# A change to a kernel

A Trainium2 kernel in Tile. Each change is traced through the code before it is run; then its result is given, and at the end why.

## The inputs

From the reference program:

~~~python
D_MODEL = 1024
BATCH = 1
SEQ = 256
DEPTH = 2
N_A = DEPTH // 2
N_B = DEPTH - N_A
CONV_W = 3
N_HEADS = 8
HEAD_DIM = D_MODEL // N_HEADS
BLOCK = 256
TOPK = 3
Q_CHUNK = 32
ROT_DIM = HEAD_DIM // 4
ROPE_THETA = 500000.0
MEM_LEN = 256
MEM_HEADS = 4
MEM_HEAD_DIM = D_MODEL // MEM_HEADS
D_FF = ((8 * D_MODEL + 3 * 256 - 1) // (3 * 256)) * 256
EPS = 1e-6
kernel_name = "yoco_shortconv_moba_hybrid"
_drawn_inputs = setup_inputs
def setup_inputs(seed: int = 0) -> dict:
    key = jax.random.key(seed)
    ks = jax.random.split(key, 24)
    f32 = jnp.float32
    def w(k, shape, fan_in):
        return jax.random.normal(k, shape, f32) * (fan_in ** -0.5)
    def gain(k, shape):
        return 1.0 + 0.02 * jax.random.normal(k, shape, f32)
    x = jax.random.normal(ks[0], (BATCH, SEQ, D_MODEL), f32)
    mem = jax.random.normal(ks[1], (BATCH, MEM_LEN, D_MODEL), f32)
    offset = jax.random.randint(ks[2], (BATCH, 1), 0, 8192, dtype=jnp.int32)
    positions = offset + jnp.arange(SEQ, dtype=jnp.int32)[None, :]
    return {
        "x": x,
        "mem": mem,
        "positions": positions,
        "norm_mix": gain(ks[3], (DEPTH, D_MODEL)),
        "norm_mem": gain(ks[4], (DEPTH, D_MODEL)),
        "norm_memkv": gain(ks[5], (DEPTH, D_MODEL)),
        "norm_ffn": gain(ks[6], (DEPTH, D_MODEL)),
        "norm_final": gain(ks[7], (D_MODEL,)),
        "conv_w_in": w(ks[8], (N_A, D_MODEL, 3 * D_MODEL), D_MODEL),
        "conv_w": w(ks[9], (N_A, CONV_W, D_MODEL), CONV_W),
        "conv_w_out": w(ks[10], (N_A, D_MODEL, D_MODEL), D_MODEL),
        "kv_norm": gain(ks[11], (D_MODEL,)),
        "w_kv": w(ks[12], (D_MODEL, 2 * D_MODEL), D_MODEL),
        "moba_w_q": w(ks[13], (N_B, D_MODEL, D_MODEL), D_MODEL),
        "moba_w_o": w(ks[14], (N_B, D_MODEL, D_MODEL), D_MODEL),
        "mem_w_q": w(ks[15], (DEPTH, D_MODEL, D_MODEL), D_MODEL),
        "mem_w_kv": w(ks[16], (DEPTH, D_MODEL, 2 * D_MODEL), D_MODEL),
        "mem_w_o": w(ks[17], (DEPTH, D_MODEL, D_MODEL), D_MODEL),
        "ffn_w_gu": w(ks[18], (DEPTH, D_MODEL, 2 * D_FF), D_MODEL),
        "ffn_w_down": w(ks[19], (DEPTH, D_FF, D_MODEL), D_FF),
    }
def setup_inputs(seed=0):
    import zlib
    import numpy as np
    out = dict(_drawn_inputs(seed))
    spreads = {}
    factors = {'norm_mem': 8.0, 'norm_memkv': 8.0, 'norm_ffn': 3.506, 'norm_final': 2.867, 'kv_norm': 8.0}
    for name, (base, spread) in spreads.items():
        noise = np.random.default_rng([zlib.crc32(name.encode()), seed]).standard_normal(out[name].shape)
        drawn = base * np.exp(spread * noise) if base else spread * noise
        out[name] = __import__('jax').numpy.asarray(drawn.astype(out[name].dtype))
    for name, factor in factors.items():
        out[name] = (out[name] * factor).astype(out[name].dtype)
    return out
~~~

## The kernel

This version passes the check below. Parts that the changes do not touch are left out, as marked.

~~~python
import math
from contextlib import ExitStack
import numpy as np
import concourse.bass as bass
import concourse.tile as tile
from concourse import mybir
from concourse._compat import with_exitstack
from concourse.masks import make_identity
F32 = mybir.dt.float32
F32R = mybir.dt.float32r
BF16 = mybir.dt.bfloat16
I32 = mybir.dt.int32
AF = mybir.ActivationFunctionType
OP = mybir.AluOpType
AX = mybir.AxisListType
P = 128
D = 1024
KD = D // P
T = 256
NH = 8
MH = 4
ROT = 32
HR = ROT // 2
DFF = 2816
NP = DFF // 256
EPS = 1e-6
MASKED = -1e30
LAG = 3
ROW_PAIRS = 2
RAWS = 5
WBUFS = 10
HALVES = 8
PAIRS = 4
SLACK = 100
COLD = 4700
HOLD = 300
AMPLE = 4
BANKWISE = 5
class Clock:
    COST = {"act": (50, 0.875), "dve": (67, 1.04), "pool": (460, 0.0)}
    def __init__(self):
        self.free = dict(pe=1300.0, act=0.0, dve=0.0, pool=0.0, dma=0.0)
        self.writes = {}
        self.last = 0.0
        self.table = None
    @property
    def now(self):
        return self.free["pe"]
    @staticmethod
    def span(ap):
        if ap.space == bass.MemoryType.PSUM:
            return ap.tensor.name, 0, 0
        return ap.tensor.name, ap.offset, ap.offset + sum(st * (n - 1) for st, n in ap.ap[1:])
    def ready(self, ap):
        name, a, b = self.span(ap)
        return max((t for c, d, t in self.writes.get(name, ()) if c <= b and a <= d), default=0.0)
    def note(self, engine, ns, outs, ins, latency=140):
        if engine == "pe" and self.now < COLD:
            ns *= 2
        start = max([self.free[engine]] + [self.ready(i) for i in ins])
        self.free[engine] = start + ns
        self.last = start + ns + latency
        for o in outs:
            name, a, b = self.span(o)
            kept = [w for w in self.writes.get(name, ()) if not (a <= w[0] and w[1] <= b)]
            self.writes[name] = kept + [(a, b, self.last)]
class Timed:
    def __init__(self, clock, name, engine):
        self.clock, self.name, self.engine = clock, name, engine
    def __getattr__(self, op):
        call = getattr(self.engine, op)
        def issue(out, *args, **kw):
            extra = [kw[k] for k in ("accum_out",) if kw.get(k) is not None]
            ins = [a for a in list(args) + list(kw.values()) if isinstance(a, bass.AP)]
            fixed, each = self.clock.COST[self.name]
            aps = sum(math.prod(a.shape[1:]) == 1 for a in ins)
            wide = max([math.prod(a.shape[1:]) for a in [out] + ins])
            for func in args:
                if func in (AF.Exp, AF.Silu, AF.Sin) and func != self.clock.table:
                    self.clock.table = func
                    fixed += 1280
            self.clock.note(self.name, fixed + each * wide + 80 * aps, [out] + extra,
                            [a for a in ins if not any(a is e for e in extra)])
            return call(out, *args, **kw)
        return issue
class Side:
    def __init__(self, clock, **free):
        self.clock = clock
        self.open = []
        self.free = free
        self.feed = None
    def start(self, gen):
        item = [0.0, gen, False, False, False]
        self.open.append(item)
        self.step(item, self.clock.last)
        return item
    def step(self, item, last=0.0):
# ... lines 98 to 100 left out
        try:
            self.clock.last = last
            pause = next(item[1])
            item[0] = self.clock.last if pause is None else self.clock.now + pause
            item[4] = pause == 0
        except StopIteration:
# ... lines 107 to 109 left out
    def poll(self):
        for item in sorted(self.open, key=lambda i: i[0]):
            if not item[2] and item[0] <= self.clock.now:
                self.step(item)
        soon = any(self.clock.now <= i[0] <= self.clock.now + HOLD for i in self.open)
        self.feed.pump(soon)
    def others(self, item=None):
        for other in list(self.open):
            if other is not item and not other[2]:
                self.step(other)
    def finish(self, item):
        while not item[2]:
            self.step(item)
            if not item[2] and item[4]:
                self.others(item)
    def hold(self, kind):
        while not self.free[kind]:
            yield 0
        self.free[kind] -= 1
    def grab(self, kind):
        while not self.free[kind]:
            self.others()
        self.free[kind] -= 1
    def give(self, kind):
        self.free[kind] += 1
class Feed:
    def __init__(self, clock, items, load, high, low):
        self.clock, self.items, self.load, self.high, self.low = clock, items, load, high, low
        self.loaded = self.highs = self.lows = self.taken = self.freed = 0
        self.raw, self.ready = {}, {}
        self.hooks = {}
        self.limit = 5
    def load_to(self, n):
        while self.loaded < min(n, self.limit, len(self.items)):
            for hook in self.hooks.pop(self.loaded, ()):
                hook()
            self.raw[self.loaded] = self.load(self.items[self.loaded])
            self.loaded += 1
    def next_high(self):
        n = self.highs
        assert n - self.freed < WBUFS
        self.clock.free["act"] = max(self.clock.free["act"], self.clock.now)
        self.load_to(n + 1)
        self.ready[n] = self.high(self.items[n], self.raw[n])
        self.highs += 1
    def next_low(self):
        n = self.lows
        self.low(self.items[n], self.raw.pop(n), *self.ready[n])
        self.lows += 1
        self.load_to(self.lows + RAWS)
    def pump(self, soon):
        if soon and self.lows - self.taken >= AMPLE:
            return
        now, free = self.clock.now, self.clock.free
        n = self.lows
        if n < self.highs and free["dve"] <= now + SLACK and self.clock.ready(self.ready[n][0]) <= now + SLACK:
            self.next_low()
        n = self.highs
        if n < self.loaded and n - self.freed < WBUFS and free["act"] <= now + SLACK:
            if self.clock.ready(self.raw[n]) <= now + SLACK:
                self.next_high()
    def split_next(self):
        self.next_high()
        self.next_low()
    def take(self, name):
        n = self.taken
        assert self.items[n]["name"] == name, (name, self.items[n]["name"])
        self.taken += 1
        while self.highs <= n:
            self.next_high()
        while self.lows <= n:
            self.next_low()
        return self.ready.pop(n)
    def free(self, n=1):
        self.freed += n
class Act:
    def __init__(self, side, units):
        self.side, self.units, self.jobs = side, units, {}
    def parts(self, k, c=slice(None)):
        return [self.units[k // 4][:, k % 4, r, c] for r in range(2)]
    def need(self, k, halves=(0, 1)):
        for h in halves:
            for key in ((h, k // 4), (h, ("head", k // 2))):
                for job in self.jobs.pop(key, ()):
                    self.side.finish(job)
    def add_job(self, h, g, job):
        self.jobs.setdefault((h, g), []).append(job)
@with_exitstack
def yoco_kernel(
    ctx: ExitStack,
    tc: tile.TileContext,
    x, mem, positions, norm_mix, norm_mem, norm_memkv, norm_ffn, norm_final,
    conv_w_in, conv_w, conv_w_out, kv_norm, w_kv, moba_w_q, moba_w_o,
    mem_w_q, mem_w_kv, mem_w_o, ffn_w_gu, ffn_w_down, out,
):
    nc = tc.nc
    inv_freq = [float(np.float32(500000.0 ** (-2.0 * i / ROT))) for i in range(HR)]
    const = ctx.enter_context(tc.tile_pool(name="const", bufs=1))
    raws = ctx.enter_context(tc.tile_pool(name="raws", bufs=RAWS))
    wts = ctx.enter_context(tc.tile_pool(name="wts", bufs=WBUFS))
    acts = ctx.enter_context(tc.tile_pool(name="acts", bufs=8))
    halves = ctx.enter_context(tc.tile_pool(name="halves", bufs=HALVES))
    gains = ctx.enter_context(tc.tile_pool(name="gains", bufs=1))
    small = ctx.enter_context(tc.tile_pool(name="small", bufs=4))
    pairs = ctx.enter_context(tc.tile_pool(name="pairs", bufs=PAIRS))
    feat = ctx.enter_context(tc.tile_pool(name="feat", bufs=2))
    ps_acc = ctx.enter_context(tc.tile_pool(name="ps_acc", bufs=4, space=bass.MemoryType.PSUM))
    ps_gu = ctx.enter_context(tc.tile_pool(name="ps_gu", bufs=2, space=bass.MemoryType.PSUM))
    ps_tp = ctx.enter_context(tc.tile_pool(name="ps_tp", bufs=2, space=bass.MemoryType.PSUM))
    ctx.enter_context(tc.manual_schedule())
    clock = Clock()
    vector, scalar, pool = (Timed(clock, n, e) for n, e in
                            (("dve", nc.vector), ("act", nc.scalar), ("pool", nc.gpsimd)))
    side = Side(clock, tp=2, gu=2, half=HALVES, pair=PAIRS)
    def acc_tile(name):
        return ps_acc.tile([P, 512], F32, tag="acc", name=name)
    def gu_tile(name):
        return ps_gu.tile([P, 2, T], F32, tag="gu", name=name)
    def tp_tile(name):
        return ps_tp.tile([P, 4, P], F32, tag="tp", name=name)
    def half_tile(name, shape=(P, 512)):
        side.grab("half")
        return held_half(name, shape)
    def held_half(name, shape=(P, 512)):
        return halves.tile(list(shape), F32, tag="half", name=name)
    def new_act(name):
        return Act(side, [acts.tile([P, 4, 2, T], F32R, tag="unit", name=f"{name}_{g}") for g in range(2)])
    def unit_f32(name, shape):
        return acts.tile(shape, F32, tag="unit", name=name)
    def tok(h):
        return slice(h * P, (h + 1) * P)
    def bank(b):
        return slice(b * 512, (b + 1) * 512)
    def mm(o, l, r, start, stop, ns):
        nc.tensor.matmul(o, l, r, start=start, stop=stop)
        clock.note("pe", ns, [o], [l, r], 200)
    def transpose(o, i):
        nc.tensor.transpose(o, i, ident[:i.shape[0], :i.shape[0]])
        clock.note("pe", 109, [o], [i], 200)
    def mm3(o, a, b, start, stop):
        ns = 0.4167 * math.prod(b[0].shape[1:]) + 2
        mm(o, a[0], b[1], start, False, ns)
        side.poll()
        mm(o, a[1], b[0], False, False, ns)
        side.poll()
        mm(o, a[0], b[0], False, stop, ns)
    def load(dst, src):
        nc.sync.dma_start(dst, src)
        clock.free["dma"] = max(clock.free["dma"], clock.now + 1100)
        clock.note("dma", 1.43 * math.prod(dst.shape[1:]), [dst], [], 900)
    def row_plan(name, w, c0, gain=None, pieces=1):
        return [dict(name=f"{name}_{k}", src=w[k * P:(k + 1) * P, c0:c0 + D], a=1, b=D,
                     gain=None if gain is None else (gain, k), pieces=pieces if k < 2 else 1) for k in range(KD)]
    def col_plan(name, w, c0):
        return [dict(name=f"{name}_{g}", src=w[g * 512:(g + 1) * 512, c0:c0 + T], a=4, b=T, gain=None, pieces=1)
                for g in range(2)]
    def load_chunk(it):
        raw = raws.tile([P, it["a"], it["b"]], F32, tag="raw", name=f"raw_{it['name']}")
        src = it["src"].rearrange("(a p) n -> p a n", p=P)
        n = it["b"] // it["pieces"]
        for i in range(it["pieces"]):
            load(raw[:, :, i * n:(i + 1) * n], src[:, :, i * n:(i + 1) * n])
        return raw
    def split(hi, lo, src):
        scalar.copy(hi, src)
        vector.tensor_sub(lo, src, hi)
    def chunk_pieces(it):
        n = it["b"] // it["pieces"]
        return [slice(i * n, (i + 1) * n) for i in range(it["pieces"])]
    def split_high(it, raw):
        hi = wts.tile([P, it["a"], it["b"]], F32R, tag="hi", name=f"hi_{it['name']}")
        lo = wts.tile([P, it["a"], it["b"]], F32R, tag="lo", name=f"lo_{it['name']}")
        for c in chunk_pieces(it):
            if it["gain"] is None:
                scalar.copy(hi[:, :, c], raw[:, :, c])
            else:
                scalar.activation(hi[:, :, c], raw[:, :, c], AF.Copy, scale=gain_col(*it["gain"]))
        return hi, lo
    def split_low(it, raw, hi, lo):
        for c in chunk_pieces(it):
            if it["gain"] is None:
                vector.tensor_sub(lo[:, :, c], raw[:, :, c], hi[:, :, c])
            else:
                vector.scalar_tensor_tensor(lo[:, :, c], raw[:, :, c], gain_col(*it["gain"]), hi[:, :, c],
                                            op0=OP.mult, op1=OP.subtract)
    def ffn_steps():
        steps, n = [], 0
        for jp in range(NP):
            steps.append(("gu", jp))
            while jp >= ROW_PAIRS and n < min(jp - 2, NP - LAG):
                steps.append(("down", n))
                n += 1
        return steps, list(range(n, NP))
    def ffn_plan(l):
        steps, last = ffn_steps()
        plan = []
        for kind, jp in steps + [("down", jp) for jp in last]:
            if kind == "gu":
                plan += col_plan(f"wg{l}_{jp}", ffn_w_gu[l], jp * T)
                plan += col_plan(f"wu{l}_{jp}", ffn_w_gu[l], DFF + jp * T)
            else:
                for k in (2 * jp, 2 * jp + 1):
                    plan.append(dict(name=f"wd{l}_{k}", src=ffn_w_down[l][k * P:(k + 1) * P, :], a=1, b=D,
                                     gain=None, pieces=1))
        return plan
    def q_plan(l):
        return [it for jp in range(4) for it in col_plan(f"mq{l}_{jp}", mem_w_q[l], jp * T)]
# ... lines 317 to 325 left out
    plan += q_plan(1) + row_plan("mo1", mem_w_o[1], 0) + ffn_plan(1)
    feed = side.feed = Feed(clock, plan, load_chunk, split_high, split_low)
    def mm_rows(acc, act, k, h, w, b, start, stop):
        act.need(k, (h,))
        mm3(acc, act.parts(k, tok(h)), [r[:, 0, bank(b)] for r in w], start, stop)
        side.poll()
    def mm_cols(acc, act, w, j):
        for k in range(KD):
            act.need(k)
            x_both = act.units[k // 4][:, k % 4].rearrange("p r t -> p (r t)")
            hi, lo = (r[:, k % 4, j * P:(j + 1) * P] for r in w[k // 4])
            mm(acc.rearrange("p r t -> p (r t)"), hi, x_both, k == 0, False, 0.4167 * 2 * T + 2)
            side.poll()
            mm(acc[:, 0, :], lo, act.parts(k)[0], False, k == KD - 1, 0.4167 * T + 2)
            side.poll()
    def col_sum(acc, t):
        scalar.copy(t, acc[:, 1, :])
        yield
        vector.tensor_add(t, t, acc[:, 0, :])
        yield
    STRAIGHT = [(0, k, b) for k in range(KD) for b in range(2)] + \
        [(1, k, b) for k in range(BANKWISE) for b in range(2)] + \
        [(1, k, b) for b in range(2) for k in range(BANKWISE, KD)]
    LATE = [(0, k, b) for k in range(6) for b in range(2)] + [(1, k, b) for k in range(2) for b in range(2)] + \
# ... lines 350 to 352 left out
    def proj_rows(act, name, done, order=STRAIGHT):
        chunks, accs = {}, {}
        for h, k, b in order:
            if (h, b) not in accs:
                accs[h, b] = acc_tile(f"acc_{name}_{h}_{b}")
            if k not in chunks:
                chunks[k] = feed.take(f"{name}_{k}")
            if h == 1 and b == 1:
                feed.free()
            mm_rows(accs[h, b], act, k, h, chunks[k], b, k == 0, k == KD - 1)
            if k == KD - 1:
                done(h, b, accs[h, b])
# ... lines 365 to 381 left out
    def split_steps(hi, lo, pt, kind="tp"):
        scalar.copy(hi, pt)
        yield
        vector.tensor_sub(lo, pt, hi)
        side.give(kind)
        yield
    def square_half(src, ss, b):
        junk = small.tile([P, 512], BF16, tag="junk", name="junk", bufs=2)
        scalar.activation(junk[:, :src.shape[1]], src, AF.Square, accum_out=ss[:, b:b + 1])
    def rstd_from(ss, rs):
        part = small.tile([P, 1], F32, tag="msp", name="msp")
        vector.tensor_scalar(part, ss[:, 0:1], 1.0 / D, EPS, op0=OP.mult, op1=OP.add)
        ms = small.tile([P, 1], F32, tag="ms", name="ms")
        vector.tensor_scalar(ms, ss[:, 1:2], 1.0 / D, part, op0=OP.mult, op1=OP.add)
        pool.tensor_tensor(rs, ms, neg_half, op=OP.pow)
    def load_gain(vec, name):
        g = gains.tile([P, D], F32, tag="gain", name=name)
        load(g, bass.AP(tensor=vec.tensor, offset=vec.offset, ap=[[0, P], [1, D]]))
        return g
    def keep(dst, acc, scale, b):
        if b == 0:
            scalar.activation(dst, acc, AF.Copy, scale=scale)
        else:
            vector.tensor_scalar(dst, acc, scale, None, op0=OP.mult)
    ident = const.tile([P, P], F32, name="ident")
    make_identity(nc, ident)
    neg_half = const.tile([P, 1], F32, name="neg_half")
    nc.gpsimd.memset(neg_half, -0.5)
    ones = const.tile([P, P], F32, name="ones")
    nc.gpsimd.memset(ones, 1.0)
    m_rs = const.tile([P, 2], F32, name="m_rs")
    m_rsb = const.tile([P, T], F32, name="m_rsb")
    g_cols = const.tile([P, 2, 7 * KD], F32, name="g_cols")
    GAINS = {"memkv0": (0, 0), "memkv1": (0, 1), "mem0": (1, 0), "mem1": (1, 1), "kv": (1, 2), "mix1": (1, 3)}
    def gain_col(name, k):
        t, i = GAINS[name]
        return g_cols[:, t, i * KD + k:i * KD + k + 1]
    def load_mem(h):
        ms = []
        for b in range(2):
            m = half_tile(f"m_{h}_{b}")
            load(m, mem[0, tok(h), bank(b)])
            ms.append(m)
        return ms
    def load_rows(n, vecs, name):
        r = half_tile(name)
        at = 0
        for v in vecs:
            v = v.rearrange("a (j p) -> (a j) p", p=P) if len(v.shape) == 2 else v.rearrange("(j p) -> j p", p=P)
            nc.sync.dma_start(r[at:at + v.shape[0], :P], v)
            at += v.shape[0]
        return r[:at, :P]
    m0, m1 = [None, None], [None, None]
    def load_start(b):
        for h, m in enumerate((m0, m1)):
            m[b] = half_tile(f"m_{h}_{b}")
            load(m[b], mem[0, tok(h), bank(b)])
    load_start(0)
    g_rows0 = load_rows(16, [norm_memkv], "g_rows0")
    mT0 = new_act("mT0")
    feed.load_to(2)
    load_start(1)
    feed.load_to(RAWS)
    warm = acc_tile("warm")
    def warm_up(n):
        for _ in range(n):
            transpose(warm[:, :P], ident)
    warm_up(10)
    def cols_from_rows(t, rows):
        pt = tp_tile("pt_g")
        transpose(pt[:, 0, :rows.shape[0]], rows)
        vector.tensor_copy(g_cols[:, t, :rows.shape[0]], pt[:, 0, :rows.shape[0]])
    def start_transpose(i):
        h, g = divmod(i, 2)
        pt = tp_tile("pt_m")
        for j in range(4):
            transpose(pt[:, j, :], (m0, m1)[h][g][:, j * P:(j + 1) * P])
        return pt
    def start_split(i, pt):
        h, g = divmod(i, 2)
        u = mT0.units[g]
        split(u[:, :, 0, tok(h)], u[:, :, 1, tok(h)], pt)
    pt0 = start_transpose(0)
    cols_ps = acc_tile("cols_ps")
    transpose(cols_ps[:, :16], g_rows0)
    side.give("half")
    vector.tensor_copy(g_cols[:, 0, :16], cols_ps[:, :16])
    start_split(0, pt0)
    start_split(2, start_transpose(2))
    feed.split_next()
    warm_up(6)
    def turn_rest():
        for i in (1, 3):
            while clock.ready(m0[1] if i == 1 else m1[1]) > clock.now:
                yield 100
            yield from turn_parts((m0, m1)[i // 2][1], mT0, i // 2, 1)
    rest_job = side.start(turn_rest())
    for h in range(2):
        mT0.add_job(h, 1, rest_job)
    def mem_rstd(ms, h):
        ss = small.tile([P, 2], F32, tag="ss", name="ss")
        for b in range(2):
            square_half(ms[b], ss, b)
        yield
        rstd_from(ss, m_rs[:, h:h + 1])
    def start_rstd():
        yield 9000
        yield from mem_rstd(m0, 0)
        yield
        yield from mem_rstd(m1, 1)
        side.finish(rest_job)
        for _ in range(4):
            side.give("half")
        yield 3000
        yield from side.hold("tp")
        pb = tp_tile("pb_rs")
        for h in range(2):
            diag = small.tile([P, P], F32, tag="diag", name="diag", bufs=1)
            vector.tensor_scalar(diag, ident, m_rs[:, h:h + 1], None, op0=OP.mult)
            yield
            mm(pb[:, h, :], ones, diag, True, True, 218)
            yield
        vector.tensor_copy(m_rsb, pb[:, :2, :].rearrange("p a b -> p (a b)"))
        side.give("tp")
    rstd_job = side.start(start_rstd())
    def mem_keys(name, mT, wait, ready=None):
        kT = Act(side, [])
        accs = [acc_tile(f"acc_{name}_{b}") for b in range(4)]
        def bank_done(b):
            yield wait[b]
            yield from side.hold("half")
            k_sb = held_half("k_sb", (P, 2, T))
            vector.tensor_mul(k_sb, accs[b].rearrange("p (a t) -> p a t", a=2),
                                 m_rsb[:, None, :].to_broadcast([P, 2, T]))
            yield
            u, j0 = kT.units[b // 2], 2 * (b % 2)
            scalar.copy(u[:, j0:j0 + 2, 0, :], k_sb)
            yield
            vector.tensor_sub(u[:, j0:j0 + 2, 1, :], k_sb, u[:, j0:j0 + 2, 0, :])
            side.give("half")
        def step(k, w, j, passes=((0, 0), (0, 1), (1, 0))):
            acc = accs[j // 2][:, (j % 2) * T:(j % 2 + 1) * T]
            mT.need(k)
            x = mT.parts(k)
            for a, b in passes:
                mm(acc, w[a][:, 0, j * P:(j + 1) * P], x[b], k == a == b == 0 and j % 2 == 0,
                   k == KD - 1 and a == 1 and j % 2 == 1, 0.4167 * T + 2)
                side.poll()
        for k in range(KD - 2):
            w = feed.take(f"{name}_{k}")
            if k == 0:
                for j0 in (0, 4):
                    for one in ((0, 0), (0, 1), (1, 0)):
                        for j in range(j0, j0 + 4):
                            step(k, w, j, (one,))
                feed.free()
                continue
            for j in range(KD):
                if j == KD - 1:
                    feed.free()
                step(k, w, j)
        ws = [feed.take(f"{name}_{k}") for k in (KD - 2, KD - 1)]
        for b in range(4):
            for i in range(2):
                for j in (2 * b, 2 * b + 1):
                    step(KD - 2 + i, ws[i], j)
            if ready is not None:
                side.finish(ready)
            if b % 2 == 0:
                kT.units.append(acts.tile([P, 4, 2, T], F32R, tag="unit", name=f"{name}_u{b // 2}"))
            kT.add_job(b % 2, b // 2, side.start(bank_done(b)))
        feed.free(2)
        return kT
    def mem_values(name, mT):
        vs = [acts.tile([P, 2, D], F32R, tag="unit", name=f"{name}_{h}") for h in range(2)]
        def keep_parts(h, b, acc):
            hi, lo = (vs[h][:, r, bank(b)] for r in range(2))
            scalar.activation(hi, acc, AF.Copy, scale=m_rs[:, h:h + 1])
            yield
            vector.scalar_tensor_tensor(lo, acc, m_rs[:, h:h + 1], hi, op0=OP.mult, op1=OP.subtract)
        jobs = []
        proj_rows(mT, name, lambda h, b, acc: jobs.append(side.start(keep_parts(h, b, acc))))
        return vs, jobs
    x_sb = const.tile([P, 2, D], F32, name="x_sb")
    stats, rstd = {}, {}
    def squares(h, b):
        if b == 0:
            stats[h] = small.tile([P, 2], F32, tag="ss", name="ss")
        square_half(x_sb[:, h, bank(b)], stats[h], b)
        if b == 1:
            yield
            rstd[h] = small.tile([P, 1], F32, tag="rs", name="rs")
            rstd_from(stats[h], rstd[h])
            yield
    class Plain:
        def __init__(self, name, gain=None):
            self.act = None
            self.name, self.gain = name, gain
        def fill(self, h, b):
            if self.act is None:
                self.act = new_act(self.name)
            def run():
                yield
                yield from turn_parts(x_sb[:, h, bank(b)], self.act, h, b, self.gain)
                yield from squares(h, b)
            self.act.add_job(h, b, side.start(run()))
    class Normed:
        def __init__(self, name, vec):
            self.act = None
            self.name, self.vec = name, vec
        def load_gain(self):
            self.gain = load_gain(self.vec, f"g_{self.name}")
        def fill(self, h, b):
            if self.act is None:
                self.act = new_act(self.name)
            if b == 0:
                self.first = side.start(self.square_first(h))
            else:
                job = side.start(self.run(h, self.first))
                for g in range(2):
                    self.act.add_job(h, g, job)
        def square_first(self, h):
            yield
            yield from squares(h, 0)
        def run(self, h, first):
            yield
            side.finish(first)
            yield from squares(h, 1)
            hns = []
            for g in range(2):
                yield from side.hold("half")
                hn = held_half("hn")
                vector.scalar_tensor_tensor(hn, x_sb[:, h, bank(g)], rstd[h], self.gain[:, bank(g)],
                                               op0=OP.mult, op1=OP.mult)
                hns.append(hn)
            yield
            for g in range(2):
                yield from turn_parts(hns[g], self.act, h, g)
                side.give("half")
    def residual(into):
        def done(h, b, acc):
            xs = x_sb[:, h, bank(b)]
            vector.tensor_add(xs, xs, acc)
            into.fill(h, b)
        return done
    in_mix = Normed("mix0", norm_mix[0])
    cs = const.tile([P, 2, 2, ROT], F32, name="cs")
    causal = const.tile([P, P], F32, name="causal")
    cw = const.tile([P, 3 * KD], F32, name="cw")
    def tables():
        nc.gpsimd.memset(causal, 0.0)
        nc.gpsimd.affine_select(out=causal, in_=causal, compare_op=OP.is_ge, fill=MASKED, base=0,
                                pattern=[[-1, P]], channel_multiplier=1)
        freq = const.tile([P, HR], F32, name="freq")
        for i in range(HR):
            nc.gpsimd.memset(freq[:, i:i + 1], inv_freq[i])
        g_rows1 = load_rows(32, [norm_mem, kv_norm, norm_mix[1]], "g_rows1")
        cw_rows = load_rows(3 * KD, [conv_w[0]], "cw_rows")
        pos_i = const.tile([P, 2], I32, name="pos_i")
        with nc.allow_non_contiguous_dma(reason="256 positions"):
            nc.sync.dma_start(pos_i, positions[0].rearrange("(h p) -> p h", p=P))
        yield 12000
        yield from side.hold("tp")
        pt = tp_tile("pt_c")
        transpose(pt[:, 0, :32], g_rows1)
        transpose(pt[:, 1, :3 * KD], cw_rows)
        side.give("half")
        side.give("half")
        yield
        vector.tensor_copy(g_cols[:, 1, :32], pt[:, 0, :32])
        vector.tensor_copy(cw, pt[:, 1, :3 * KD])
        side.give("tp")
        yield 25000
        pos_f = const.tile([P, 2], F32, name="pos_f")
        vector.tensor_copy(pos_f, pos_i)
        ang = const.tile([P, 2, HR], F32, name="ang")
        for h in range(2):
            vector.tensor_scalar(ang[:, h, :], freq, pos_f[:, h:h + 1], None, op0=OP.mult)
        turns = const.tile([P, 2, HR], F32, name="turns")
        magic = 1.5 * 2.0 ** 23
        vector.tensor_scalar(turns, ang, 1.0 / (2.0 * math.pi), magic, op0=OP.mult, op1=OP.add)
        yield
        vector.tensor_scalar(turns, turns, magic, None, op0=OP.subtract)
        rest = 2.0 * math.pi
        for bits in (5, 16, 24, 60):
            part = math.floor(rest * 2.0 ** bits) / 2.0 ** bits
            rest -= part
            vector.scalar_tensor_tensor(ang, turns, -part, ang, op0=OP.mult, op1=OP.add)
            yield
        lim = 3.1415925
        vector.tensor_scalar(ang, ang, lim, -lim, op0=OP.min, op1=OP.max)
        yield
        cosang = const.tile([P, 2, HR], F32, name="cosang")
        vector.scalar_tensor_tensor(cosang, ang, -1.0, ang, op0=OP.mult, op1=OP.max)
        vector.tensor_scalar(cosang, cosang, -1.0, math.pi / 2, op0=OP.mult, op1=OP.add)
        yield
        for i in range(2):
            scalar.activation(cs[:, :, 1, i * HR:(i + 1) * HR], ang, AF.Sin)
            scalar.activation(cs[:, :, 0, i * HR:(i + 1) * HR], cosang, AF.Sin)
        yield
    def start_x():
        in_mix.load_gain()
        for h in range(2):
            for b in range(2):
                load(x_sb[:, h, bank(b)], x[0, tok(h), bank(b)])
        def norm_x():
            while clock.ready(x_sb[:, 0, bank(0)]) > clock.now:
                yield 200
            for h in range(2):
                for b in range(2):
                    in_mix.fill(h, b)
                    yield 500
        x_job.append(side.start(norm_x()))
    x_job = []
    feed.hooks[5] = [start_x]
    feed.hooks[12] = [lambda: side.start(tables())]
    feed.limit = len(plan)
    feed.load_to(feed.lows + RAWS)
    memk0 = mem_keys("memk0", mT0, (1, 3000, 6000, 9000), rstd_job)
    def short_conv(act, into):
        yT = new_act("yT")
        def gate_sum(acc, c):
            yield from col_sum(acc, c)
            side.give("gu")
        def conv(j, acc, pieces, jobs):
            z, u = pieces
            yield from col_sum(acc, u)
            side.give("gu")
            side.finish(jobs[0])
            vector.tensor_mul(z, z, u)
            yield
            y = u
            scalar.activation(y, z, AF.Copy, scale=cw[:, 2 * KD + j:2 * KD + j + 1])
            yield
            for i in (1, 2):
                tap = cw[:, (2 - i) * KD + j:(2 - i) * KD + j + 1]
                vector.scalar_tensor_tensor(y[:, i:], z[:, :T - i], tap, y[:, i:], op0=OP.mult, op1=OP.add)
            yield
        def out_gate(j, acc, pieces, jobs):
            b = feat.tile([P, T], F32, tag="f2", name="b_sb")
            yield from col_sum(acc, b)
            side.finish(jobs[1])
            y = pieces[1]
            vector.tensor_mul(y, y, b)
            yield
            u = yT.units[j // 4]
            scalar.copy(u[:, j % 4, 0, :], y)
            yield
            vector.tensor_sub(u[:, j % 4, 1, :], y, u[:, j % 4, 0, :])
            yield
        for jp in range(4):
            wc, wu, wb = ([feed.take(f"{name}_{jp}_{g}") for g in range(2)] for name in ("wc", "wu", "wb"))
            for jj in range(2):
                j = 2 * jp + jj
                pieces = [feat.tile([P, T], F32, tag=f"f{i}", name=f"conv{i}") for i in range(2)]
                jobs = []
                for i, w in enumerate((wc, wu)):
                    side.grab("gu")
                    cu = gu_tile("cu")
                    mm_cols(cu, act, w, jj)
                    if jj:
                        feed.free(2)
                    jobs.append(side.start(gate_sum(cu, pieces[i]) if i == 0 else conv(j, cu, pieces, jobs)))
                pb = acc_tile("pb").rearrange("p (r t) -> p r t", r=2)
                mm_cols(pb, act, wb, jj)
                if jj:
                    feed.free(2)
                job = side.start(out_gate(j, pb, pieces, jobs))
                for h in range(2):
                    yT.add_job(h, j // 4, job)
        proj_rows(yT, "cout", residual(into))
    def softmax(s, p, scale, minus):
        mx = small.tile([P, 2], F32, tag="mx", name="mx")
        vector.tensor_reduce(mx, s, axis=AX.X, op=OP.max)
        nb = small.tile([P, 2], F32, tag="nb", name="nb")
        if isinstance(minus, float):
# ... lines 758 to 761 left out
        sums = small.tile([P, 2], F32, tag="sums", name="sums")
# ... lines 763 to 768 left out
        ri = small.tile([P, 2], F32, tag="ri", name="ri")
# ... lines 770 to 773 left out
    def mem_attention(l, kT, values, src, into):
# ... lines 775 to 777 left out
        sc = small.tile([P, 2, 2], F32, tag="sc", name="sc", bufs=1)
        def scales():
            for h in range(2):
                for i, f in enumerate((1.0 / 16.0, -1.0 / 16.0)):
                    vector.tensor_scalar(sc[:, i, h:h + 1], rstd[h], f, None, op0=OP.mult)
            yield
        def q_part(acc, q, dt):
            t = feat.tile([P, T], F32, tag=f"f{dt}", name="q_sb")
            yield from col_sum(acc, t)
            scalar.copy(q[:, dt, 0, :], t)
            yield
            vector.tensor_sub(q[:, dt, 1, :], t, q[:, dt, 0, :])
            yield
        def attend(n, q, q_jobs):
            yield
            for job in q_jobs:
                while not job[2]:
                    yield 0
            yield from side.hold("gu")
# ... lines 797 to 814 left out
            pT = pairs.tile([P, 2, 2, T], F32R, tag="pair", name="pT")
            yield
            yield from split_steps(pT[:, :, 0, :], pT[:, :, 1, :], pt.rearrange("p (m h) t -> p m (h t)", m=2))
            for job in v_jobs:
                side.finish(job)
            yield from side.hold("tp")
            po = tp_tile("po").rearrange("p (d h) t -> p d (h t)", d=2)
# ... lines 822 to 831 left out
        for jp in range(4):
            w = [feed.take(f"mq{l}_{jp}_{g}") for g in range(2)]
            side.grab("pair")
            q = pairs.tile([P, 2, 2, T], F32R, tag="pair", name="q")
            q_jobs = []
            for dt in range(2):
                acc = acc_tile("q_acc").rearrange("p (r t) -> p r t", r=2)
                mm_cols(acc, act, w, dt)
                if jp == dt == 0:
                    side.start(scales())
                q_jobs.append(side.start(q_part(acc, q, dt)))
            feed.free(2)
            job = side.start(attend(jp, q, q_jobs))
            for h in range(2):
                oT.add_job(h, ("head", jp), job)
        proj_rows(oT, f"mo{l}", residual(into), LATE)
    def swiglu(l, src, done, fine_end=False, at_end=None):
        act = src.act
        guT = Act(side, [])
        def unit_of(j):
            if j // 4 == len(guT.units):
                guT.units.append(acts.tile([P, 4, 2, T], F32R, tag="unit", name=f"guT{l}_{j // 4}"))
            return guT.units[j // 4], j % 4
        def gu_w(jp):
            return [[feed.take(f"{name}{l}_{jp}_{g}") for g in range(2)] for name in ("wg", "wu")]
        def silu(src):
            sg = feat.tile([P, T], F32, tag="f0", name="sg")
            scalar.activation(sg, src, AF.Silu)
            return sg
        def times(sg, up):
            gg = feat.tile([P, T], F32, tag="f1", name="gg")
            vector.tensor_mul(gg, up, sg)
            return gg
# ... lines 865 to 874 left out
            def turn():
                sg = silu(gu[:, 0, :])
                yield
                gg = times(sg, gu[:, 1, :])
                side.give("gu")
                yield
                yield from side.hold("tp")
                pt = tp_tile("pt_g")
                for i in range(2):
                    transpose(pt[:, i, :], gg[:, i * P:(i + 1) * P])
                yield
                yield from split_steps(u[:, j0:j0 + 2, 0, tok(h)], u[:, j0:j0 + 2, 1, tok(h)], pt[:, :2, :])
            guT.add_job(h, jp // 2, side.start(turn()))
        def gate_up(jp):
            w = gu_w(jp)
            for jj in range(2):
                u, j = unit_of(2 * jp + jj)
                pieces = [feat.tile([P, T], F32, tag=f"f{i}", name=f"gu_sb{i}") for i in range(2)]
                gate = None
                for part in range(2):
# ... lines 895 to 897 left out
                    if jj:
                        feed.free(2)
                    if part == 0:
                        gate = side.start(gate_steps(gu, pieces[0]))
# ... lines 902 to 905 left out
        def gate_steps(gu, g):
            yield from col_sum(gu, g)
            side.give("gu")
            scalar.activation(g, g, AF.Silu)
            yield
        def up_steps(gu, pieces, gate, hi, lo):
            yield from col_sum(gu, pieces[1])
            side.give("gu")
            side.finish(gate)
            g, up = pieces
            vector.tensor_mul(up, up, g)
            yield
            scalar.copy(hi, up)
            yield
            vector.tensor_sub(lo, up, hi)
            yield
        def down_w(jp):
            return [feed.take(f"wd{l}_{2 * jp + i}") for i in range(2)]
        def down(jp, w, h, b, acc=None, c=(0, 512), first=0, end=NP - 1):
            for i in range(2):
                k = 2 * jp + i
                guT.need(k, (h,))
                mm3(accs[h][b][:, c[0]:c[1]] if acc is None else acc, guT.parts(k, tok(h)),
                    [r[:, 0, b * 512 + c[0]:b * 512 + c[1]] for r in w[i]],
                    k == 2 * first, k == 2 * end + 1)
                side.poll()
        first = [gu_w(jp) for jp in range(ROW_PAIRS)]
        for h in range(2):
            for jp in range(ROW_PAIRS):
                gate_up_rows(jp, first[jp], h)
                if h == 1:
                    feed.free(4)
        accs = [[acc_tile(f"ff{l}_{h}_{b}") for b in range(2)] for h in range(2)]
        steps, last = ffn_steps()
        for kind, jp in steps[ROW_PAIRS:]:
            if kind == "gu":
                gate_up(jp)
            else:
                w = down_w(jp)
                for h in range(2):
                    for b in range(2):
                        if h == b == 1:
                            feed.free(2)
                        down(jp, w, h, b)
        if at_end is not None:
            at_end()
        ws = {jp: down_w(jp) for jp in last}
        for h in range(2):
            for b in range(2):
# ... lines 955 to 966 left out
                else:
                    for jp in last:
                        if h == b == 1:
                            feed.free(2)
                        down(jp, ws[jp], h, b)
                    done(h, b, accs[h][b])
    def moba(src, into):
# ... lines 974 to 979 left out
        def turned(dst, key):
            def turn(h, b, acc, r):
# ... lines 982 to 984 left out
                t = small.tile([P, 2, 4, ROT], F32, tag="rope", name="rope", bufs=1)
                for i in range(2):
                    vector.tensor_mul(t[:, i], v[:, :, :ROT], cs[:, h, i:i + 1, :].to_broadcast([P, 4, ROT]))
                vector.tensor_sub(v[:, :, :HR], t[:, 0, :, :HR], t[:, 1, :, HR:])
                vector.tensor_add(v[:, :, HR:ROT], t[:, 0, :, HR:], t[:, 1, :, :HR])
                yield
                yield from side.hold("tp")
# ... lines 992 to 1002 left out
            def done(h, b, acc):
                turning[key, h, b] = side.start(turn(h, b, acc, half_tile("r")))
            return done
        def attend(h, hp, oT):
            m = (h + 1) * P
            for hh in range(h + 1):
                for key in "qk":
                    side.finish(turning[key, hh, hp // 2])
            yield from side.hold("gu")
            s = gu_tile("s1")
# ... lines 1013 to 1032 left out
            yield
            while any((hh, hp // 2) not in v_jobs for hh in range(h + 1)):
                yield 200
            yield from side.hold("tp")
# ... lines 1037 to 1049 left out
        def mem_bank(g):
            mT1.units.append(acts.tile([P, 4, 2, T], F32R, tag="unit", name=f"mT1_{g}"))
            def turn_mem(h):
                yield 2000 * h
                yield from turn_parts(m_rows[h][g], mT1, h, g)
                side.give("half")
            for h in range(2):
                mT1.add_job(h, g, side.start(turn_mem(h)))
        mem_bank(0)
        oT = new_act("oT_moba")
        def attend_all():
            yield 1500
            for h in range(2):
                for hp in range(4):
                    attending[h, hp] = side.start(attend(h, hp, oT))
                    yield 4000
        every = side.start(attend_all())
        v_jobs = {}
        def keep_v(h, b, acc):
            keep(v_sb[:, h, bank(b)], acc, rstd[h], b)
            v_jobs[h, b] = True
        proj_rows(act, "v1", keep_v)
        mem_bank(1)
        memk1 = mem_keys("memk1", mT1, (1, 1, 3000, 6000))
        side.finish(every)
        for job in attending.values():
            side.finish(job)
        proj_rows(oT, "o1", residual(into))
        return memk1, mT1
    fin = {}
    def finish(h, b, acc, c=(0, 512)):
        g = fin["gain"]
        cols = slice(b * 512 + c[0], b * 512 + c[1])
        end = cols.stop == D
        xs = x_sb[:, h, cols]
        vector.tensor_add(xs, xs, acc)
        junk = small.tile([P, 512], BF16, tag="junk", name="junk", bufs=2)
        sq = small.tile([P, 1], F32, tag="sq", name="sq")
        scalar.activation(junk[:, :xs.shape[1]], xs, AF.Square, accum_out=sq)
        ms = small.tile([P, 1], F32, tag="ms", name="ms")
        vector.tensor_scalar(ms, sq, 1.0 / D, EPS if b == 0 else fin["ms"], op0=OP.mult, op1=OP.add)
        fin["ms"] = ms
        if b == 0:
            fin["y"] = half_tile("y0")
            vector.tensor_mul(fin["y"], xs, g[:, cols])
        if end:
            rs = small.tile([P, 1], F32, tag="rs", name="rs")
            pool.tensor_tensor(rs, ms, neg_half, op=OP.pow)
            y0 = fin["y"]
            scalar.activation(y0, y0, AF.Copy, scale=rs)
            nc.scalar.dma_start(out[0, tok(h), bank(0)], y0)
            y1 = half_tile("y1")
            vector.scalar_tensor_tensor(y1, x_sb[:, h, bank(1)], rs, g[:, bank(1)], op0=OP.mult, op1=OP.mult)
            nc.sync.dma_start(out[0, tok(h), bank(1)], y1)
    in_mem0, in_mem1, in_moba = Plain("mem0", "mem0"), Plain("mem1", "mem1"), Plain("moba")
    in_ffn0, in_ffn1 = Normed("ffn0", norm_ffn[0]), Normed("ffn1", norm_ffn[1])
    side.finish(x_job[0])
    short_conv(in_mix.act, in_mem0)
    memv0 = mem_values("memv0", mT0)
    mem_attention(0, memk0, memv0, in_mem0, in_ffn0)
    swiglu(0, in_ffn0, residual(in_moba))
    memk1, mT1 = moba(in_moba, in_mem1)
    memv1 = mem_values("memv1", mT1)
    mem_attention(1, memk1, memv1, in_mem1, in_ffn1)
    swiglu(1, in_ffn1, finish, fine_end=True, at_end=lambda: fin.update(gain=load_gain(norm_final, "g_final")))
_INS = ["x", "mem", "positions", "norm_mix", "norm_mem", "norm_memkv", "norm_ffn", "norm_final",
        "conv_w_in", "conv_w", "conv_w_out", "kv_norm", "w_kv", "moba_w_q", "moba_w_o",
        "mem_w_q", "mem_w_kv", "mem_w_o", "ffn_w_gu", "ffn_w_down"]
def kernel(**inputs):
    import concourse.bacc as bacc
    from concourse.bass_utils import run_bass_kernel_spmd
    nc = bacc.Bacc("TRN2", target_bir_lowering=False, num_devices=1, dynamic_dma_scratch_size=1024)
    arrays, args = {}, []
    for name in _INS:
        a = np.ascontiguousarray(inputs[name])
        arrays[f"in_{name}_dram"] = a
        args.append(nc.dram_tensor(f"in_{name}_dram", a.shape, mybir.dt.from_np(a.dtype), kind="ExternalInput").ap())
    args.append(nc.dram_tensor("out_dram", (1, T, D), F32, kind="ExternalOutput").ap())
    with tile.TileContext(nc) as tc:
        yoco_kernel(tc, *args)
    r = run_bass_kernel_spmd(nc, [arrays], core_ids=[0])
    return r.results[0]["out_dram"]
~~~

## The check

Each version is built for the chip and then run in the instruction-level simulator with its race detector on. The run must end, and the outputs must be finite and agree with the reference within bounds. A version can fail by a data race, a semaphore race, a deadlock, NaN or inf, wrong values, a read of memory that it has not written, or a refusal by the build. The simulator fills memory that was never written with NaN and refuses most reads of bytes that still belong to an earlier tile. Tile gives a tile its slot at its first write; tiles of one tag take their slots in the order in which the code first writes them, while other ready work may be reordered; a deadlock over slots is found when the kernel is built.

## Change 1, to the kernel above

~~~diff
--- before.py
+++ after.py
@@ -485,7 +485,7 @@
         yield
         rstd_from(ss, m_rs[:, h:h + 1])
     def start_rstd():
-        yield 9000
+        yield 14000
         yield from mem_rstd(m0, 0)
         yield
         yield from mem_rstd(m1, 1)
@@ -693,8 +693,8 @@
                     yield 500
         x_job.append(side.start(norm_x()))
     x_job = []
-    feed.hooks[5] = [start_x]
-    feed.hooks[12] = [lambda: side.start(tables())]
+    feed.hooks[6] = [start_x]
+    feed.hooks[15] = [lambda: side.start(tables())]
     feed.limit = len(plan)
     feed.load_to(feed.lows + RAWS)
     memk0 = mem_keys("memk0", mT0, (1, 3000, 6000, 9000), rstd_job)
~~~

### Trace

1. Hunks in order.
 - `yield 9000` becomes `yield 14000` in `start_rstd`. This delays the squares of `m0`/`m1` (tag `half`), `m_rs`, the `tp` tile `pb_rs`, and `m_rsb`.
 - Hook 5 becomes 6: `start_x` (gain tile, four `x_sb` loads, `norm_x`) fires one chunk load later.
 - Hook 12 becomes 15: `tables()` (`causal`, `g_cols[:, 1]`, `cw`, `cs`, two `half` tiles, one `tp`) fires three chunk loads later.

2. Does the later `start_rstd` let `m_rsb` be read early? `mem_keys(..., rstd_job)` runs `if ready is not None: side.finish(ready)` before the first `bank_done` starts, so every step through `vector.tensor_copy(m_rsb, ...)` is issued before `vector.tensor_mul(k_sb, ..., m_rsb...)`. `memv0` reads `m_rs` later still. Closed by that `finish`.

3. Do `half` slots run out? Starting at 8, five are grabbed for m and `g_rows0`, and one is given back, leaving 4. The x norms hold at most 4 through `side.hold`; `tables` takes 2 through `grab`, which steps the other jobs until a slot is given. The four m slots come back after 14000. While `start_rstd` waits its item is pausable, and `others()` steps it regardless of time. No cycle is seen.

4. Can `x_job[0]` be missing? Hook 6 needs `load_to(7)`, so lows = 2. At the hunk, lows = 1 and `load_to(6)` loads items 0..5 only. Inside `mem_keys`, `feed.take("memk0_1")` forces lows to 2, so hook 6 fires there at the latest. `x_job` and `in_mix` exist by then, and `side.finish(x_job[0])` comes after. `load_gain` precedes `norm_x`. This closes.

5. Is `cw` written before its first read? The writer is `vector.tensor_copy(cw, pt[:, 1, :3 * KD])` in `tables`, after `yield 12000`, a `tp` hold, two transposes and one more yield. The reader is `scalar.activation(y, z, AF.Copy, scale=cw[:, 2 * KD + j:...])` in `conv`. No job handle of `tables` is kept: the hook is `lambda: side.start(tables())`, and `short_conv` finishes only `jobs[0]`. The order rests on the clock alone, so it has to be counted.

6. DMA clock: it starts at 2400. m pieces take 732 each and chunks 1464. Raw0 ends at 5328, raw1 6792, m again to 8256, raw2 9720, raw3 11184, raw4 12649, raw5 14113. Hook 6 then puts 1464 + 2928 ahead of raw6: x ends at 18505, raw6 19969, raw7 21434, raw8 22898, raw9 24362, raw10 25826. Readiness adds 900.

7. When does hook 15 fire? Item 15 loads at lows = 11, after the low part of item 10. Raw10 is ready near 26.7 us, and its high copy takes 946 + 140, so the low is issued near 27.6 us. `WBUFS` does not block (highs 11, freed about 6). `tables` then sleeps until about 39.6 us, and with its transposes and second yield the `cw` copy is issued near 40 us. Under hook 12 the trigger was item 7's low, near 23.4 us, putting the copy near 36 us.

8. When is `cw` read? PE: warm-ups and transposes end near 6.1 us. A memk0 chunk is 24 x 109 = 2.6 us. Chunk 2 waits for its low part until about 13.1 us, chunks 2..7 take 15.7, and x transposes and the diag matmuls add about 2.2, giving roughly 31 us. `mm_cols` costs 8 x (215 + 109) = 2.6 us, so wc and wu for j = 0 end near 36.2 us. The copy, add and multiply of `conv` take about 1.5 us, so the `cw` read is issued near 37.7 us, perhaps 39 with ScalarE or VectorE busy.

9. Comparison: the old order was 36 before 37.7, which agrees with a passing version. The new one is about 40 after 37.7 to 39. Could something push `tables` forward? `others()` steps every open job regardless of its pause. `side.grab("gu")` calls it only when both are held. For j = 0, `gu` is 2, then 1, so neither grab spins unless an attention job holds one, and none exists yet. `finish` calls `others` only when a job ends a step with pause 0, that is in `hold`. `finish(rstd_job)` could do so only if `tp` were short, before `tables` starts. No forcing line is found before conv 0.

10. Later places: `g_cols[:, 1]` ("mem0") is read after `cout`, and `cs` in moba, both far later. Part of `step` and the plan order after memk0 are left out; the estimate assumes wc/wu/wb chunks follow, in take order.

11. Weighing: `m_rsb` and x are closed by explicit finishes, and no cycle over slots is seen. `cw` is guarded only by modelled time, and the shift of about 4.3 us exceeds the former lead of about 2 us. The first conv tap would then read `cw` bytes nothing has written. The margin is a microsecond or two, so some doubt stays. The forecast is a read of unwritten memory.

Verdict before the run: it reads memory that it has not written, or goes out of bounds (chance of passing: 35 in 100).

### Result

The version read memory that it had not written, or went out of bounds.

~~~text
RuntimeError: Attempt to read data for sbuf tensor cw_172 (id: 29) accessed memory that's uninitialized
~~~

## Trying a fix

Steps 5 and 7 to 9 found it: `cw_172` is the const tile `cw`, read by `conv` with only modelled time after its copy in `tables`, which `hooks[15]` delays. A finish before `conv` starts must order them; `cs` has the same gap before `moba`.

~~~diff
--- before.py
+++ after.py
@@ -652,4 +652,6 @@
         vector.tensor_copy(cw, pt[:, 1, :3 * KD])
         side.give("tp")
+        cols_job.append(side.start(angles(freq, pos_i)))
+    def angles(freq, pos_i):
         yield 25000
         pos_f = const.tile([P, 2], F32, name="pos_f")
@@ -694,6 +696,7 @@
         x_job.append(side.start(norm_x()))
     x_job = []
+    cols_job = []
     feed.hooks[6] = [start_x]
-    feed.hooks[15] = [lambda: side.start(tables())]
+    feed.hooks[15] = [lambda: cols_job.append(side.start(tables()))]
     feed.limit = len(plan)
     feed.load_to(feed.lows + RAWS)
@@ -740,4 +743,6 @@
                     cu = gu_tile("cu")
                     mm_cols(cu, act, w, jj)
+                    if i:
+                        side.finish(cols_job[0])
                     if jj:
                         feed.free(2)
@@ -1109,4 +1114,5 @@
     mem_attention(0, memk0, memv0, in_mem0, in_ffn0)
     swiglu(0, in_ffn0, residual(in_moba))
+    side.finish(cols_job[1])
     memk1, mT1 = moba(in_moba, in_mem1)
     memv1 = mem_values("memv1", mT1)
~~~

Taking `wb_0_1`, item 13, forces 14 lows and loads past item 15, so `cols_job[0]` exists before the first `conv`. Finishing it there issues the `cw` copy first; Tile makes the transposes wait for their loads. `angles` keeps its own pause and is finished before `cs` is read. The risk is `finish` waiting on `tp`, but it steps the other jobs to free it. A second hidden fault is possible but unlikely. Chance of passing: 90 in 100.

The patched version passed the check.

The run confirms that finishing the column job before each `conv` starts orders the write before the read; the patched version was not run on a chip. The patch cures the fault and keeps the later hooks and delay. It gives up what remains of the 12000 pause when the `finish` comes first. The `finish` before `moba` closes the gap at `cs`, where no run showed a fault; no run tested that hunk alone.

## Why change 1 failed

The rule, from the code and the message: the issuing code set the order, and a read issued before its only write has nothing to wait for. In the kernel first shown, only the modelled lead of the earlier hook protected the read. A chip would be harmed too: by the code's order the first conv tap would scale by whatever bytes lay in the tile (not run).

The trace in hindsight. Steps 5 to 8 decided it, and the recount holds: item 10's low near 27.6 us, plus 12 us, against a tap near 38 us.

Step 5, "`short_conv` finishes only `jobs[0]`": `out_gate` also has `side.finish(jobs[1])`; neither is `tables`.

Step 9, pause 0 "that is in `hold`": `attend` also has `yield 0`. Its "No forcing line is found before conv 0" passed over `mm_cols`, whose `act.need(k)` finishes x jobs that hold `half` and may call `others`; the result shows that this did not bring the write forward in time.

Step 10 puts the read of "mem0" after `cout`, but `residual(into)` calls `into.fill` as each sum of `cout` ends, so the first reads can come inside it, still after the convs. The step also rested on the left-out plan, yet the assert in `take` settles that wc, wu and wb follow memk0. The patched version relies on that order for its job handle. The first result settles step 11's margin doubt.

To carry over. When a change moves a hook or delay that sets when a background generator runs, or moves a reader of its tiles, find each tile it writes and check that the code issues the write before the read, for example by a `finish` on that job's handle. If only modelled time separates them, count both times.
